# A change to a kernel

A Trainium2 kernel in Tile for eight cores. Each change is traced through the code before it is run; then its result is given, and at the end why.

## The reference

~~~python
import jax, jax.numpy as jnp
from jax import lax
import numpy as np
D_MODEL = 2048
BATCH = 1
SEQ = 256
DEPTH = 2
RET_HEADS = 8
RET_QK_DIM = D_MODEL // 16
RET_V_DIM = 2 * RET_QK_DIM
RET_QK_WIDTH = RET_HEADS * RET_QK_DIM
RET_V_WIDTH = RET_HEADS * RET_V_DIM
RET_CHUNK = 128
RET_ROT_BASE = 10000.0
SWA_HEAD_DIM = 64
SWA_Q_HEADS = D_MODEL // SWA_HEAD_DIM
SWA_KV_HEADS = 8
SWA_Q_WIDTH = SWA_Q_HEADS * SWA_HEAD_DIM
SWA_KV_WIDTH = SWA_KV_HEADS * SWA_HEAD_DIM
SWA_WINDOW = 128
SWA_BLOCK = 128
IN_SPLITS = (RET_QK_WIDTH, RET_QK_WIDTH, RET_V_WIDTH, RET_V_WIDTH,
             SWA_Q_WIDTH, SWA_KV_WIDTH, SWA_KV_WIDTH, SWA_Q_WIDTH,
             D_MODEL, D_MODEL)
IN_WIDTH = sum(IN_SPLITS)
EPS = 1e-6
kernel_name = "hybrid_retention_swa_sink_adaln"
def rms_norm(x, w):
    xf = x.astype(jnp.float32)
    y = xf * lax.rsqrt(jnp.mean(xf * xf, axis=-1, keepdims=True) + EPS)
    return (y * w.astype(jnp.float32)).astype(x.dtype)
def rotate(x, pos):
    half = x.shape[-1] // 2
    inv = 1.0 / (RET_ROT_BASE ** jnp.linspace(0.0, 1.0, half, dtype=jnp.float32))
    ang = pos[:, None] * inv[None, :]
    cos = jnp.cos(ang)[None, :, None, :]
    sin = jnp.sin(ang)[None, :, None, :]
    x1, x2 = x[..., :half], x[..., half:]
    return jnp.concatenate([x1 * cos - x2 * sin, x2 * cos + x1 * sin], axis=-1)
def retention(q, k, v):
    b, s, h, _ = q.shape
    nc = s // RET_CHUNK
    log_g = jnp.log1p(-jnp.exp2(-5.0 - jnp.arange(h, dtype=jnp.float32)))
    idx = jnp.arange(RET_CHUNK, dtype=jnp.float32)
    rel = idx[:, None] - idx[None, :]
    decay = jnp.where(rel >= 0, jnp.exp(log_g[:, None, None] * jnp.maximum(rel, 0.0)), 0.0)
    xi = jnp.exp(log_g[None, :] * (idx[:, None] + 1.0))[None, :, :, None]
    zeta = jnp.exp(log_g[None, :] * (RET_CHUNK - 1.0 - idx[:, None]))[None, :, :, None]
    g_chunk = jnp.exp(log_g * RET_CHUNK)[None, :, None, None]
    def to_chunks(t):
        return jnp.moveaxis(t.reshape(b, nc, RET_CHUNK, h, t.shape[-1]), 1, 0)
    def step(state, inp):
        qc, kc, vc = inp
        scores = jnp.einsum('bnhd,bmhd->bhnm', qc, kc) * decay
        inner = jnp.einsum('bhnm,bmhe->bnhe', scores, vc)
        cross = jnp.einsum('bnhd,bhde->bnhe', qc, state) * xi
        new_state = state * g_chunk + jnp.einsum('bmhd,bmhe->bhde', kc * zeta, vc)
        return new_state, inner + cross
    s0 = jnp.zeros((b, h, q.shape[-1], v.shape[-1]), jnp.float32)
    _, out = lax.scan(step, s0, (to_chunks(q), to_chunks(k), to_chunks(v)))
    return jnp.moveaxis(out, 0, 1).reshape(b, s, h, v.shape[-1])
def sliding_window_attention(q, k, v, sinks):
    b, s, hq, dh = q.shape
    hkv = k.shape[2]
    g = hq // hkv
    nb = s // SWA_BLOCK
    qb = q.reshape(b, nb, SWA_BLOCK, hkv, g, dh)
    def band(t):
        tb = t.reshape(b, nb, SWA_BLOCK, hkv, dh)
        prev = jnp.pad(tb, ((0, 0), (1, 0), (0, 0), (0, 0), (0, 0)))[:, :-1]
        return jnp.concatenate([prev, tb], axis=2)
    kb, vb = band(k), band(v)
    scores = jnp.einsum('bnqhgd,bnkhd->bnhgqk', qb, kb).astype(jnp.float32) * (dh ** -0.5)
    qi = jnp.arange(SWA_BLOCK)[:, None]
    ki = jnp.arange(2 * SWA_BLOCK)[None, :]
    dist = qi + SWA_BLOCK - ki
    in_window = (dist >= 0) & (dist < SWA_WINDOW)
    not_first = (jnp.arange(nb) > 0)[:, None, None]
    allowed = in_window[None] & (not_first | (ki >= SWA_BLOCK)[None])
    scores = jnp.where(allowed[None, :, None, None], scores, -jnp.inf)
    sink = sinks.astype(jnp.float32).reshape(hkv, g)[None, None, :, :, None, None]
    m = jnp.maximum(jnp.max(scores, axis=-1, keepdims=True), sink)
    p = jnp.exp(scores - m)
    probs = (p / (jnp.sum(p, axis=-1, keepdims=True) + jnp.exp(sink - m))).astype(v.dtype)
    out = jnp.einsum('bnhgqk,bnkhd->bnqhgd', probs, vb)
    return out.reshape(b, s, hq * dh)
def hybrid_layer(x, c_act, pos, norm_w, ada_w, ada_b, w_in, ret_gn_w, sinks, w_ret_o, w_swa_o, w_out):
    b, s, _ = x.shape
    shift, scale, gate = jnp.split(c_act @ ada_w + ada_b, 3, axis=-1)
    u = rms_norm(x, norm_w) * (1.0 + scale[:, None, :]) + shift[:, None, :]
    proj = u @ w_in
    offsets = []
    acc = 0
    for w in IN_SPLITS[:-1]:
        acc += w
        offsets.append(acc)
    rq, rk, rv, rg, sq, sk, sv, sg, mg_ret, mg_swa = jnp.split(proj, offsets, axis=-1)
    rq = rotate(rq.reshape(b, s, RET_HEADS, RET_QK_DIM).astype(jnp.float32), pos)
    rk = rotate(rk.reshape(b, s, RET_HEADS, RET_QK_DIM).astype(jnp.float32), pos) * (RET_QK_DIM ** -0.5)
    rv = rv.reshape(b, s, RET_HEADS, RET_V_DIM).astype(jnp.float32)
    r = retention(rq, rk, rv)
    mu = jnp.mean(r, axis=-1, keepdims=True)
    var = jnp.mean(jnp.square(r - mu), axis=-1, keepdims=True)
    r = ((r - mu) * lax.rsqrt(var + EPS)).reshape(b, s, RET_V_WIDTH)
    r = (r * ret_gn_w.astype(jnp.float32)).astype(x.dtype) * jax.nn.silu(rg)
    ret_y = r @ w_ret_o
    a = sliding_window_attention(sq.reshape(b, s, SWA_Q_HEADS, SWA_HEAD_DIM),
                                 sk.reshape(b, s, SWA_KV_HEADS, SWA_HEAD_DIM),
                                 sv.reshape(b, s, SWA_KV_HEADS, SWA_HEAD_DIM), sinks)
    swa_y = (a * jax.nn.silu(sg)) @ w_swa_o
    merged = jax.nn.sigmoid(mg_ret) * ret_y + jax.nn.sigmoid(mg_swa) * swa_y
    return x + gate[:, None, :] * (merged @ w_out)
def setup_float32(seed: int = 0) -> dict:
    key = jax.random.key(0)
    ks = jax.random.split(key, 14)
    d = D_MODEL
    f32 = jnp.float32
    nrm = lambda k, shape: jax.random.normal(k, shape, f32)
    return {
        "x": nrm(ks[0], (BATCH, SEQ, d)),
        "c": nrm(ks[1], (BATCH, d)),
        "norm_w": 1.0 + 0.02 * nrm(ks[2], (DEPTH, d)),
        "ada_w": nrm(ks[3], (DEPTH, d, 3 * d)) * (0.5 * d ** -0.5),
        "ada_b": 0.01 * nrm(ks[4], (DEPTH, 3 * d)),
        "w_in": nrm(ks[5], (DEPTH, d, IN_WIDTH)) * (d ** -0.5),
        "ret_gn_w": 1.0 + 0.02 * nrm(ks[6], (DEPTH, RET_V_WIDTH)),
        "attn_sinks": nrm(ks[7], (DEPTH, SWA_Q_HEADS)),
        "w_ret_o": nrm(ks[8], (DEPTH, RET_V_WIDTH, d)) * (RET_V_WIDTH ** -0.5),
        "w_swa_o": nrm(ks[9], (DEPTH, SWA_Q_WIDTH, d)) * (SWA_Q_WIDTH ** -0.5),
        "w_out": nrm(ks[10], (DEPTH, d, d)) * (d ** -0.5),
        "final_norm_w": 1.0 + 0.02 * nrm(ks[11], (d,)),
    }
def reference_float32(x, c, norm_w, ada_w, ada_b, w_in, ret_gn_w, attn_sinks, w_ret_o, w_swa_o, w_out, final_norm_w):
    c_act = jax.nn.silu(c)
    pos = jnp.arange(x.shape[1], dtype=jnp.float32)
    h = x
    for l in range(DEPTH):
        h = hybrid_layer(h, c_act, pos, norm_w[l], ada_w[l], ada_b[l], w_in[l], ret_gn_w[l],
                         attn_sinks[l], w_ret_o[l], w_swa_o[l], w_out[l])
    return rms_norm(h, final_norm_w)
_drawn_inputs = setup_float32
def setup_float32(seed=0):
    import zlib
    import numpy as np
    out = dict(_drawn_inputs(seed))
    spreads = {}
    factors = {'norm_w': 8.0, 'ada_b': 7.167, 'ret_gn_w': 8.0, 'attn_sinks': 8.0, 'final_norm_w': 2.909}
    for name, (base, spread) in spreads.items():
        noise = np.random.default_rng([zlib.crc32(name.encode()), seed]).standard_normal(out[name].shape)
        drawn = base * np.exp(spread * noise) if base else spread * noise
        out[name] = __import__('jax').numpy.asarray(drawn.astype(out[name].dtype))
    for name, factor in factors.items():
        out[name] = (out[name] * factor).astype(out[name].dtype)
    return out
def setup_inputs():
    return {k: jnp.asarray(v).astype(jnp.bfloat16) for k, v in setup_float32(0).items()}
def reference(**inputs):
    out = reference_float32(**{k: v.astype(jnp.float32) for k, v in inputs.items()})
    return jax.tree.map(lambda v: v.astype(jnp.bfloat16), out)
~~~

## The kernel

This version passes the check below. Parts that the changes do not touch are left out, as marked.

~~~python
import numpy as np
import concourse.bass as bass
from concourse import mybir
from concourse.replica_groups import get_cc_xor_peer_info
BF = mybir.dt.bfloat16
HF = mybir.dt.float16
F32 = mybir.dt.float32
ALU = mybir.AluOpType
ACT = mybir.ActivationFunctionType
AX = mybir.AxisListType
D = 2048
EPS = 1e-6
WINDOW = 4
def input_shard_spec():
    return {}
def _tables():
    half = 64
    inv = 1.0 / (10000.0 ** np.linspace(0.0, 1.0, half, dtype=np.float32).astype(np.float64))
    pos = np.arange(256, dtype=np.float64)
    ang = inv[:, None] * pos[None, :]
    cos = np.concatenate([np.cos(ang), np.cos(ang)], 0).astype(np.float32)
    sin = np.concatenate([np.sin(ang), -np.sin(ang)], 0).astype(np.float32)
    rot = np.concatenate([cos[:64], sin[:64]], 1)
    h = np.arange(8, dtype=np.float64)
    log_g = np.log1p(-np.exp2(-5.0 - h))
    par = np.stack([1 - h % 2, h % 2, log_g], 1).astype(np.float32)
    return rot, par
def kernel(tc, ins, outs):
    nc = tc.nc
    PS = bass.MemoryType.PSUM
# ... lines 31 to 38 left out
    with (
        tc.tile_pool(name="wt", bufs=1) as wp,
        tc.tile_pool(name="cst", bufs=1) as cp,
        tc.tile_pool(name="xch", bufs=1) as xp_,
        tc.tile_pool(name="wk", bufs=2) as kp,
        tc.tile_pool(name="vp", bufs=1) as vp,
        tc.tile_pool(name="psP", bufs=3, space=PS) as psP,
        tc.tile_pool(name="psA", bufs=4, space=PS) as psA,
        tc.tile_pool(name="psM", bufs=1, space=PS) as psM,
    ):
        hist = []
        hold = {}
        def load(dst, src):
            i = nc.sync.dma_start(out=dst, in_=src)
            if len(hist) >= WINDOW:
                tc.add_manual_dep(
                    i.ins, hist[-WINDOW].ins.name,
                    mybir.DependencyInfo(mybir.DependencyClass.Sync, mybir.DependencyReason.DATA),
                    reason="load window")
            hist.append(i)
        def load_cols(dst, mat, col0, width, kper=None, order=None):
            v = mat.rearrange("(k p) n -> p k n", p=128)
            if kper is None:
                kper = max(1, min(16, 1024 // width))
            for k0 in order or range(0, 16, kper):
                load(dst[:, k0:k0 + kper, :], v[:, k0:k0 + kper, bass.ds(sp * width + col0, width)])
        rows = cp.tile([64, 128], BF, name="rows")
        nc.vector.memset(rows[:], 0.0)
        vrow = cp.tile([32, 256], BF, name="vrow")
        nc.vector.memset(vrow[:], 0.0)
        xn = wp.tile([128, 2, 2048], BF, name="xn", tag="w_swa_o")
        xv = x.rearrange("(h p) d -> p h d", p=128)
        ident = cp.tile([128, 128], BF, name="ident")
        nc.gpsimd.memset(ident[:], 1.0)
        nc.gpsimd.affine_select(ident[:], ident[:], pattern=[[-1, 128]], compare_op=ALU.is_equal, fill=0.0, base=0, channel_multiplier=1)
        ident_h = cp.tile([128, 128], HF, name="ident_h")
# ... lines 75 to 79 left out
        warm = cp.tile([128, 1], F32, name="warm")
# ... lines 81 to 86 left out
        xo = cp.tile([128, 2, 256], BF, name="xo")
        NW, GN, AB = 6, 8, 0
        KORD = [k // 2 + 8 * (k % 2) for k in range(16)]
        sink_b = cp.tile([128, 2, 4], BF, name="sink_b")
        def vec_rows(r0, vec2d):
            nc.sync.dma_start(out=vrow[r0:r0 + vec2d.shape[0], :], in_=vec2d[:, bass.ds(sp * 256, 256)])
        ada = ins["ada_w"]
        ada_t = {}
        def load_ada(l, part):
            t = wp.tile([128, 16, 256], BF, name="ada", tag="ada%d" % (part % 2))
            load_cols(t, ada[l], part * D, 256)
            ada_t[l, part] = t
        WA, WG, WM, WO, WS, WX = {}, {}, {}, {}, {}, {}
        def load_A(l):
            w = ins["w_in"][l]
            t = wp.tile([128, 16, 896], BF, name="wA")
            load_cols(t[:, :, 256:512], w, 6144, 256, order=(0, 8, 4, 12) if l == 0 else None)
            v = w.rearrange("(k p) n -> p k n", p=128)
            for k0 in range(0, 16, 4):
# ... lines 106 to 114 left out
        def load_G(l):
            w = ins["w_in"][l]
            t = wp.tile([128, 16, 512], BF, name="wG")
            load_cols(t[:, :, 0:256], w, 4096, 256)
            load_cols(t[:, :, 256:512], w, 9216, 256)
            WG[l] = t
        def load_M(l):
            w = ins["w_in"][l]
            t = wp.tile([128, 16, 512], BF, name="wM")
            load_cols(t[:, :, 0:256], w, 11264, 256)
            load_cols(t[:, :, 256:512], w, 13312, 256)
            WM[l] = t
        def load_O(l):
            for dct, nm in ((WO, "w_ret_o"), (WS, "w_swa_o")):
                t = wp.tile([128, 16, 256], BF, name=nm)
                load_cols(t, ins[nm][l], 0, 256)
                dct[l] = t
        def load_X(l):
            t = wp.tile([128, 16, 256], BF, name="wX")
            load_cols(t, ins["w_out"][l], 0, 256)
            WX[l] = t
        SH, SC, GT = 0, 1, 2
# ... lines 137 to 141 left out
        pe_po = cp.tile([128, 3], F32, name="pe_po")
        nc.sync.dma_start(out=pe_po[:], in_=par_d[bass.ds(sp, 1), :].broadcast_to([128, 3]))
        rot = cp.tile([128, 512], F32, name="rot")
# ... lines 145 to 147 left out
        dec = cp.tile([128, 2, 128], F32, name="dec")
        mask = cp.tile([128, 256], BF, name="mask")
        load_G(0)
        frow = cp.tile([128, 256], BF, name="frow")
        t0 = wp.tile([128, 8, 256], F32, name="t0", tag="wM")
        u0 = vp.tile([128, 16, 258], HF, name="u0", tag="v")
        junk = wp.tile([128, 4, 1024], BF, name="junk", tag="wX")
# ... lines 155 to 168 left out
        ident_f = cp.tile([128, 128], F32, name="ident_f")
        nc.gpsimd.memset(ident_f[:], 1.0)
        nc.gpsimd.affine_select(ident_f[:], ident_f[:], pattern=[[-1, 128]], compare_op=ALU.is_equal, fill=0.0, base=0, channel_multiplier=1)
        ones_f = cp.tile([128, 128], F32, name="ones_f")
        nc.vector.memset(ones_f[:], 1.0)
        half_f = cp.tile([128, 1], F32, name="half_f")
        nc.vector.memset(half_f[:], 0.5)
        nhalf = cp.tile([128, 1], F32, name="nhalf")
        nc.vector.memset(nhalf[:], -0.5)
        ones_b = cp.tile([128, 1], HF, name="ones_b")
        nc.vector.memset(ones_b[:], 1.0)
        lns = cp.tile([128, 1], F32, name="lns")
        nc.vector.memset(lns[:], float(np.log(128 ** -0.5 / 64)))
        kz = []
        for l in range(2):
            t = cp.tile([128, 2, 256], HF, name="kz%d" % l)
# ... lines 185 to 187 left out
        crow = cp.tile([64, 128], F32, name="crow")
        nc.scalar.activation(crow[0:16, :], rows[0:16, :], ACT.Tanh, scale=0.5)
        nc.vector.scalar_tensor_tensor(crow[0:16, :], crow[0:16, :], 1.0, rows[0:16, :], ALU.add, ALU.mult)
        chl = cp.tile([64, 128], BF, name="chl")
# ... lines 192 to 195 left out
        cact = cp.tile([128, 16, 2], BF, name="cact")
        PW = 260
        rX = {(l, h): xp_.tile([128, 8, PW], HF, name="rX%d%d" % (l, h)) for l, h in ((1, 0), (1, 1), (2, 0))}
        rX[2, 1] = rX[1, 1]
        rR = [xp_.tile([128, 8, 2, 128], HF, name="rR%d" % h) for h in range(2)]
        rA = [xp_.tile([128, 8, 2, 128], HF, name="rA%d" % h) for h in range(2)]
        rM = [xp_.tile([128, 8, 2, 128], HF, name="rM%d" % h) for h in range(2)]
        rS = [xp_.tile([128, 8, 2], F32, name="rS%d" % i) for i in range(2)]
        sX = {(l, h): xp_.tile([128, PW], HF, name="sX%d%d" % (l, h)) for l in (1, 2) for h in range(2)}
        sR = [xp_.tile([128, 2, 128], HF, name="sR%d" % h) for h in range(2)]
        sA = [xp_.tile([128, 2, 128], HF, name="sA%d" % h) for h in range(2)]
        sM = [xp_.tile([128, 2, 128], HF, name="sM%d" % h) for h in range(2)]
        sS = [xp_.tile([128, 2], F32, name="sS%d" % i) for i in range(2)]
        rP = [xp_.tile([128, 256], HF, name="rP%d" % l) for l in range(2)]
        rQ = {(l, h): xp_.tile([128, 8, l], F32, name="rQ%d%d" % (l, h)) for l in (1, 2) for h in range(2)}
        sQ = {(l, h): xp_.tile([128, l], F32, name="sQ%d%d" % (l, h)) for l in (1, 2) for h in range(2)}
# ... lines 212 to 214 left out
        with tc.collective(replica_groups=groups, shared_outs=shared, sems=2 + 1 + 4 + 12 + 2 + 4 + 1 + 1) as cc:
            sem_i = [0]
            def gather(dst, src, pat):
                send(dst, src, pat)()
            def send(dst, src, pat):
                s = cc.sems[sem_i[0]]
                sem_i[0] += 1
                inc = cc.remote_dma_broadcast_einops(dst, src, remote_sem=s, repeat=pat)
                return lambda: cc.wait_inc(s, inc, acquire=[dst])
            P3 = "R p c -> S p R c"
            P4 = "R p a c -> S p R a c"
            vecs = cp.tile([128, 32, 2], F32, name="vecs")
            def matvec(l, part):
                ps = psM.tile([128, 2, 2], F32, name="ps_mod", tag="m")
                t = ada_t[l, part]
                for j in range(2):
                    for k in range(16):
                        nc.tensor.matmul(ps[:, j, :], lhsT=t[:, k, j * 128:(j + 1) * 128], rhs=cact[:, k, :],
                                         start=k == 0, stop=k == 15)
                r = kp.tile([128, 2], F32, name="modr")
                nc.vector.tensor_reduce(r[:], ps[:], AX.X, ALU.add)
                return r
            def bias(l, part):
                return vecs[:, AB + l * 3 + part, :]
            scw = {}
            fin = {}
            gth = {}
            def mod_scale(l, mid=None):
                r = matvec(l, SC)
                if mid:
                    mid()
                t = cp.tile([128, 2], F32, name="scw%d" % l)
                nc.vector.scalar_tensor_tensor(t[:], r[:], 1.0, bias(l, SC), ALU.add, ALU.add)
                if l == 0:
                    nc.vector.tensor_tensor(sS[0][:], t[:], vecs[:, NW + l, :], ALU.mult)
                    fin["s"] = send(rS[0][:], sS[0][:], P3)
                else:
                    nc.vector.tensor_tensor(t[:], t[:], vecs[:, NW + l, :], ALU.mult)
                scw[l] = t
            def mod_shift(l):
                r = matvec(l, SH)
                if l == 0:
                    nc.vector.tensor_tensor(sS[1][:], r[:], bias(l, SH), ALU.add)
                    gather(rS[1][:], sS[1][:], P3)
                else:
                    for j in range(2):
                        nc.vector.tensor_tensor(sX[1, 1][:, 129 * j + 128:129 * j + 129], r[:, j:j + 1],
                                                bias(l, SH)[:, j:j + 1], ALU.add)
            def mod_gate(l):
                r = matvec(l, GT)
                t = cp.tile([128, 2], F32, name="gth%d" % l)
                nc.vector.tensor_tensor(t[:], r[:], bias(l, GT), ALU.add)
                nc.vector.tensor_scalar(t[:], t[:], 0.5, None, ALU.mult)
                gth[l] = t
            clock = [0.0]
            bgs = []
            def run(gen):
                for dt in gen:
                    clock[0] += dt
                    for b in list(bgs):
                        while b[1] <= clock[0]:
                            try:
                                b[1] = max(b[1], clock[0]) + next(b[0])
                            except StopIteration:
                                bgs.remove(b)
                                break
            def back(gen, delay=0.0):
                bgs.append([gen, clock[0] + delay])
            def finish():
                for _ in bgs[0][0]:
                    pass
                bgs.pop(0)
            def finish_until(n):
                while len(bgs) > n:
                    finish()
            xT = [cp.tile([128, 2, 256], F32, name="xT%d" % l) for l in range(2)]
            def pay_x(l, h, j):
                hs = slice(h * 128, (h + 1) * 128)
                w = 129 if h == 1 else 128
                last = nc.vector.tensor_scalar(sX[l, h][:, j * w:j * w + 128], xT[l][:, j, hs], scw[l][:, j:j + 1], None, ALU.mult)
                if h == 0:
                    if j == 0:
                        tc.add_manual_dep(
                            hist[hold[1]].ins, last.ins.name,
                            mybir.DependencyInfo(mybir.DependencyClass.Sync, mybir.DependencyReason.DATA),
                            reason="exchange first")
                    gather(rX[l, h][:, :, j * w:j * w + w], sX[l, h][:, j * w:j * w + w], P3)
            def send_x(l, h):
                hs = slice(h * 128, (h + 1) * 128)
                pay = sX[l, h]
                sq = kp.tile([128, 2, 128], HF, name="sq")
                nc.scalar.activation(sq[:], xT[l][:, :, hs], ACT.Square)
                yield
                if h == 1:
                    gather(rX[l, h][:].bitcast(F32), pay[:].bitcast(F32), P3)
                ps = psM.tile([128, 1], F32, name="ps_ss", tag="m")
                for j in range(2):
                    nc.tensor.matmul(ps[:], lhsT=sq[:, j, :], rhs=ones_b[:], start=j == 0, stop=j == 1)
                nc.vector.tensor_copy(sQ[l, h][:], ps[:])
                gather(rQ[l, h][:], sQ[l, h][:], P3)
            def row(col, dst):
                dg = kp.tile([128, 2, 128], F32, name="dg")
                for j in range(2):
                    nc.vector.tensor_scalar(dg[:, j, :], ident_f[:], col[:, j:j + 1], None, ALU.mult)
                ps = psP.tile([128, 256], F32, name="ps_row", tag="p")
                nc.tensor.matmul(ps[:], lhsT=ones_f[:], rhs=dg[:].rearrange("p a b -> p (a b)"), start=True, stop=True)
                nc.scalar.copy(dst, ps[:])
            def rows_x():
                ps = psP.tile([128, 2, 256], F32, name="ps_xn", tag="p")
                for h in range(2):
                    for j in range(2):
                        nc.tensor.transpose(ps[:, h, j * 128:(j + 1) * 128], xT[1][:, j, h * 128:(h + 1) * 128], ident_f[:])
                nc.scalar.copy(xT[0][:], ps[:])
            def rows_mm(pw, h, t, ks):
                for k in ks:
                    nc.tensor.matmul(pw[:], lhsT=rM[h][:, k // 2, k % 2, :], rhs=WX[1][:, k, t * 128:(t + 1) * 128],
                                     start=k == 0, stop=k == 15)
            def rows_out(pw, h, t):
                ts = slice(t * 128, (t + 1) * 128)
                a = kp.tile([128, 2, 128], F32, name="mga", tag="f512")
                nc.vector.tensor_tensor(a[:, 0, :], pw[:], fin["g"][:, ts], ALU.mult)
                nc.vector.tensor_tensor(a[:, 0, :], a[:, 0, :], xT[0][:, h, ts], ALU.add)
                nc.scalar.activation(a[:, 1, :], a[:, 0, :], ACT.Square, accum_out=sQ[2, h][:, t:t + 1])
                nc.vector.tensor_tensor(sX[2, h][:, ts], a[:, 0, :], frow[:, ts], ALU.mult)
            def stats(l, h):
                r = rQ[l, h][:]
                ms = kp.tile([128, 1], F32, name="ms")
                nc.vector.tensor_reduce(ms[:], r.rearrange("p a b -> p (a b)"), AX.X, ALU.add)
                nc.vector.tensor_scalar(ms[:], ms[:], 1.0 / D, EPS, ALU.mult, ALU.add)
                rn = kp.tile([128, 1], F32, name="rn")
                nc.gpsimd.tensor_tensor(rn[:], ms[:], nhalf[:], ALU.pow)
                return rn
            rbc = cp.tile([128, 256], F32, name="rbc")
            def drain(gen):
                for _ in gen:
                    pass
            def recv_x(h):
                rn = stats(1, h)
                dg = kp.tile([128, 2, 128], F32, name="dg")
                nc.vector.tensor_scalar(dg[:, 0, :], ident_f[:], rn[:], None, ALU.mult)
                ps = psM.tile([128, 128], F32, name="ps_bc", tag="m")
                nc.tensor.matmul(ps[:], lhsT=ones_f[:], rhs=dg[:, 0, :], start=True, stop=True)
                nc.scalar.copy(rbc[:, h * 128:(h + 1) * 128], ps[:])
            GR = dict(sq=(WA, 256, 2, 0), rqk=(WA, 0, 2, 2), skv=(WA, 512, 1, 4), rv=(WA, 640, 2, 5),
                      rg=(WG, 0, 2, 7), sg=(WG, 256, 2, 9), mr=(WM, 0, 2, 11), ms=(WM, 256, 2, 13))
            bt = cp.tile([128, 16], F32, name="bt")
            hbt = cp.tile([128, 16], F32, name="hbt")
            L = [{}, {}]
            done = set()
            def ltile(l, name, shape, dt=HF):
                if name not in L[l]:
                    L[l][name] = vp.tile(shape, dt, name="%s%d" % (name, l), tag=name)
                return L[l][name]
            pend = {}
            def swap(l):
# ... lines 370 to 381 left out
                t = vp.tile([128, 2, 256], HF, name="blend", tag="rot_b")
# ... lines 383 to 386 left out
            def proj(l, g, h=None, chunk=4):
                W, c0, nt, ti = GR[g]
                w = W[l]
                if l == 0:
                    wd = 256 if g == "sq" else 257
                    held = []
                    for t in range(nt):
                        ps = psP.tile([128, 257], F32, name="p_" + g, tag="p")
                        for i, k in enumerate(KORD):
                            nc.tensor.matmul(ps[:, 0:wd], lhsT=w[:, k, c0 + t * 128:c0 + (t + 1) * 128], rhs=u0[:, k, 0:wd],
                                             start=i == 0, stop=i == 15)
                            if i % chunk == chunk - 1:
                                yield chunk * wd * 0.000516
                        if g == "sq":
                            held.append(ps)
                            continue
                        nc.vector.tensor_copy(bt[:, ti + t:ti + t + 1], ps[:, 256:257])
                        evac0(g, t, ps[:, 0:256])
                    if g == "sq":
                        yield held
                    return
                else:
                    wd = 129 if h == 1 else 128
                    r = rX[1, h]
                    rhs = lambda k: r[:, k // 2, (k % 2) * wd:(k % 2) * wd + wd]
                ps = psP.tile([128, nt, wd], F32, name="p_" + g, tag="p")
                for t in range(nt):
                    for i, k in enumerate(list(range(0, 16, 2)) + list(range(1, 16, 2))):
                        nc.tensor.matmul(ps[:, t, :], lhsT=w[:, k, c0 + t * 128:c0 + (t + 1) * 128], rhs=rhs(k),
                                         start=i == 0, stop=i == 15)
                        if i % chunk == chunk - 1:
                            yield chunk * wd * 0.000516
                if h == 0 and (g, 1) not in pend:
                    pend[g, 0] = ps
                else:
                    if h == 1:
                        pend[g, 1] = True
                        nc.vector.tensor_copy(bt[:, ti:ti + nt], ps[:, :, 128])
                        if g in ("mr", "ms"):
                            nc.vector.tensor_scalar(hbt[:, ti:ti + nt], ps[:, :, 128], 0.5, None, ALU.mult)
                        if (g, 0) in pend:
                            evac(l, g, 0, pend.pop((g, 0)))
                    evac(l, g, h, ps)
            def sq_bias(held):
                ps = psM.tile([128, 2], F32, name="ps_sqb", tag="m")
                for t in range(2):
                    for k in range(16):
                        nc.tensor.matmul(ps[:, t:t + 1], lhsT=WA[0][:, k, 256 + t * 128:384 + t * 128], rhs=u0[:, k, 256:257],
                                         start=k == 0, stop=k == 15)
                nc.vector.tensor_copy(bt[:, 0:2], ps[:])
                for t in range(2):
                    evac0("sq", t, held[t][:, 0:256])
            def evac0(g, t, z):
                ti = GR[g][3] + t
                b = bt[:, ti:ti + 1]
                if g == "sq":
                    hi = vp.tile([128, 256], HF, name="qhi%d" % t)
# ... lines 444 to 449 left out
                elif g == "rqk":
                    cos, sin = rot[:, 0:256], rot[:, 256:512]
                    ra = vp.tile([128, 256], F32, name="rot_a%d" % t, tag="rot_a")
                    rb = vp.tile([128, 256], F32, name="rot_b%d" % t, tag="rot_b")
# ... lines 454 to 459 left out
                elif g == "skv":
                    k = kz[0]
                    b8 = kp.tile([128, 1], F32, name="b8")
                    nc.vector.tensor_scalar(b8[:], b, 0.125, None, ALU.mult)
                    zk = kp.tile([128, 256], F32, name="zk", tag="f512")
# ... lines 465 to 469 left out
                    nc.vector.tensor_copy(k[64:128, 1, :], k[0:64, 1, :])
                elif g == "rv":
                    nc.scalar.activation(ltile(0, "rvb", [128, 2, 256])[:, t, :], z[:], ACT.Identity, bias=b)
                else:
                    hb = hbt[:, ti:ti + 1]
                    nc.vector.tensor_scalar(hb, b, 0.5, None, ALU.mult)
                    if g in ("rg", "sg"):
                        th = kp.tile([128, 256], HF, name="th", tag="th")
                        nc.scalar.activation(th[:], z[:], ACT.Tanh, scale=0.5, bias=hb)
                        nc.vector.tensor_scalar(th[:], th[:], 1.0, None, ALU.add)
                        nc.vector.scalar_tensor_tensor(ltile(0, "gate", [128, 4, 256])[:, (0 if g == "rg" else 2) + t, :],
                                                       z[:], b, th[:], ALU.add, ALU.mult)
                    else:
                        nc.scalar.activation(ltile(0, "tm", [128, 4, 256])[:, (0 if g == "mr" else 2) + t, :], z[:], ACT.Tanh,
                                             scale=0.5, bias=hb)
                if t == GR[g][2] - 1:
                    done.add((0, g, None))
            def evac(l, g, h, ps):
                W, c0, nt, ti = GR[g]
                n, cs = 128, slice(h * 128, (h + 1) * 128)
                zt = kp.tile([128, 2, 128], F32, name="z", tag="z")
                nc.vector.tensor_tensor(zt[:, 0:nt, :], ps[:, :, 0:n], rbc[:, cs].unsqueeze(1).broadcast_to([128, nt, 128]), ALU.mult)
                z = zt[:, 0:nt, :]
                def biased(out):
                    for t in range(nt):
                        nc.scalar.activation(out[:, t, :], z[:, t, :], ACT.Identity, bias=bt[:, ti + t:ti + t + 1])
                bc2 = lambda t: t.unsqueeze(1).broadcast_to([t.shape[0], 2, n])
                if g == "sq":
                    biased(ltile(1, "qs", [128, 2, 256])[:, :, cs])
                elif g == "rqk":
                    zb = kp.tile([128, 2, 128], F32, name="zb", tag="zb")
                    biased(zb)
                    cos, sin = rot[:, 0:256][:, cs], rot[:, 256:512][:, cs]
                    a = vp.tile([128, 2, n], F32, name="rot_a")
                    b = vp.tile([128, 2, n], F32, name="rot_b")
# ... lines 505 to 508 left out
                    if h != 0:
                        swap(l)
                elif g == "skv":
                    kv = ltile(l, "kv", [128, 256])
                    biased(kv[:, cs].unsqueeze(1))
                    nc.vector.tensor_scalar(kz[1][0:64, 0, cs], kv[0:64, cs], 0.125, None, ALU.mult)
                    nc.vector.tensor_scalar(kz[1][64:128, 1, cs], kv[0:64, cs], 0.125, None, ALU.mult)
                elif g == "rv":
                    biased(ltile(l, "rvb", [128, 2, 256])[:, :, cs])
                elif g in ("rg", "sg"):
                    j = 0 if g == "rg" else 2
                    th = kp.tile([128, 2, n], HF, name="th", tag="th")
                    zb = kp.tile([128, 2, 128], F32, name="zb", tag="zb")
                    biased(zb)
                    nc.scalar.activation(th[:], zb[:], ACT.Tanh, scale=0.5)
                    nc.vector.scalar_tensor_tensor(ltile(l, "gate", [128, 4, 256])[:, j:j + 2, cs], th[:], 1.0, zb[:], ALU.add, ALU.mult)
                else:
                    tm = ltile(l, "tm", [128, 4, 256])
                    j = 0 if g == "mr" else 2
                    for t in range(2):
                        nc.scalar.activation(tm[:, j + t, cs], z[:, t, :], ACT.Tanh, scale=0.5, bias=hbt[:, ti + t:ti + t + 1])
                done.add((l, g, h))
            def att(l, h):
                hs = slice(h * 128, (h + 1) * 128)
                qk, qs = L[l]["qk"], L[l]["qs"]
                n = h + 1
                gated = lambda g: (l, g, None if l == 0 else h) in done
                nk = 128 * n
                k0 = 256 - nk
                ps = psA.tile([128, 2, 128], F32, name="ps_s", tag="a")
                for i in range(n):
                    nc.tensor.matmul(ps[:, 2 - n + i, :], lhsT=qk[:, 1, i * 128:(i + 1) * 128], rhs=qk[:, 0, hs], start=True, stop=True)
                pv = psA.tile([128, 3, 128], HF, name="pv", tag="a")
# ... lines 542 to 544 left out
                st = kp.tile([128, 2, 128], HF, name="st")
# ... lines 546 to 549 left out
                mx = kp.tile([128, 4], F32, name="mx")
                pss = []
                for p in range(2):
                    pw = psA.tile([128, 2, 256], F32, name="ps_w", tag="a")
                    nc.tensor.matmul(pw[:, :, 0:nk], lhsT=ident[:], rhs=mask[:, k0:].unsqueeze(1).broadcast_to([128, 2, nk]),
                                     start=True, stop=False)
                    if l == 0:
                        for e in range(2):
                            for i in range(2):
                                nc.tensor.matmul(pw[:, e, 0:nk], lhsT=qs[:, 2 * p + e, hs], rhs=kz[l][:, i, 0:nk],
                                                 start=False, stop=i == 1 and e == 1)
                    else:
                        nc.tensor.matmul(pw[:, :, 0:nk], lhsT=qs[:, p, hs], rhs=kz[l][:, :, 0:nk], start=False, stop=True)
                    nc.vector.tensor_reduce(mx[:, 2 * p:2 * p + 2], pw[:, :, 0:nk], AX.X, ALU.max)
                    pss.append(pw)
                    yield 0.3
                nm = kp.tile([128, 4], F32, name="nm")
                nc.vector.tensor_tensor(mx[:], mx[:], sink_b[:, l, :], ALU.max)
                nc.vector.tensor_scalar(nm[:], mx[:], -1.0, None, ALU.mult)
                es = kp.tile([128, 4], F32, name="es")
                nc.vector.tensor_tensor(es[:], sink_b[:, l, :], nm[:], ALU.add)
                den = kp.tile([128, 4], F32, name="den")
                pb = kp.tile([128, 4, 256], HF, name="pb")
# ... lines 573 to 576 left out
                pr = psA.tile([128, 256], F32, name="pr", tag="a")
                for i in range(n):
                    nc.tensor.matmul(pr[:], lhsT=st[:, 2 - n + i, :], rhs=L[l]["vv%d" % i][:, 64:320], start=i == 0, stop=i == n - 1)
                bn = kp.tile([128, 6], F32, name="bn")
                nc.vector.bn_stats(bn[:], pr[:])
                mv = kp.tile([128, 2], F32, name="mv")
                nc.vector.bn_aggr(mv[:], bn[:])
                gn = kp.tile([128, 1], F32, name="gn")
                nc.vector.tensor_scalar(gn[:], mv[:, 1:2], 4.0, EPS / 1024, ALU.mult, ALU.add)
                nc.gpsimd.tensor_tensor(gn[:], gn[:], nhalf[:], ALU.pow)
                ro = kp.tile([128, 256], HF, name="ro", tag="b256")
# ... lines 588 to 592 left out
                pt = psA.tile([128, 4, 2, 128], HF, name="pt_p", tag="a")
# ... lines 594 to 597 left out
                pT = kp.tile([128, 4, 2, 128], HF, name="pT")
                nc.vector.tensor_copy(pT[:, 0:2, 0:n, :], pt[:, 0:2, 0:n, :])
                nc.scalar.copy(pT[:, 2:4, 0:n, :], pt[:, 2:4, 0:n, :])
                pt = psA.tile([128, 2, 128], HF, name="pt_r", tag="a")
# ... lines 602 to 604 left out
                po = psA.tile([128, 4, 64], F32, name="po", tag="a")
# ... lines 606 to 608 left out
                ao = kp.tile([128, 4, 64], HF, name="ao", tag="b256")
# ... lines 610 to 617 left out
                pa = psA.tile([128, 2, 128], HF, name="pt_a", tag="a")
# ... lines 619 to 624 left out
            def oproj(l, h):
                hs = slice(h * 128, (h + 1) * 128)
                tm = L[l]["tm"]
                for t in range(2):
                    po = psP.tile([128, 2, 128], F32, name="po2", tag="p")
                    for i, (w, r) in enumerate(((WO[l], rR[h]), (WS[l], rA[h]))):
                        for k in range(16):
                            nc.tensor.matmul(po[:, i, :], lhsT=w[:, k, t * 128:(t + 1) * 128], rhs=r[:, k // 2, k % 2, :],
                                             start=k == 0, stop=k == 15)
                            if k % 4 == 3:
                                yield 0.264
                    a = kp.tile([128, 2, 128], F32, name="mga", tag="f512")
                    nc.vector.scalar_tensor_tensor(a[:], tm[:, t::2, hs], 1.0, po[:], ALU.add, ALU.mult)
                    nc.vector.tensor_tensor(sM[h][:, t, :], a[:, 0, :], a[:, 1, :], ALU.add)
                    if (l, h) == (1, 1):
                        gather(rM[h][:, :, t, :], sM[h][:, t, :], P3)
                if (l, h) != (1, 1):
                    gather(rM[h][:], sM[h][:], P4)
            def wout(l, h):
                hs = slice(h * 128, (h + 1) * 128)
                for t in range(2):
                    pw = psP.tile([128, 128], F32, name="pw", tag="p")
                    for k in range(16):
                        nc.tensor.matmul(pw[:], lhsT=WX[l][:, k, t * 128:(t + 1) * 128], rhs=rM[h][:, k // 2, k % 2, :],
                                         start=k == 0, stop=k == 15)
                        if k % 4 == 3:
                            yield 0.264
                    nc.vector.scalar_tensor_tensor(xT[l + 1][:, t, hs], pw[:], gth[l][:, t:t + 1], xT[l][:, t, hs], ALU.mult, ALU.add)
                    pay_x(l + 1, h, t)
            def prologue():
                ms = cp.tile([128, 2], F32, name="ms0")
                ms4 = cp.tile([128, 2, 2], F32, name="ms4")
                for q in range(2):
                    xq = xn[:, :, q * 1024:(q + 1) * 1024]
                    nc.scalar.activation(junk[:, q, :], xq[:, 0, :], ACT.Square, accum_out=ms4[:, 0, q:q + 1])
                    nc.vector.scalar_tensor_tensor(junk[:, 2 + q, :], xq[:, 1, :], 1.0, xq[:, 1, :], ALU.mult, ALU.mult,
                                                   accum_out=ms4[:, 1, q:q + 1])
                nc.vector.tensor_tensor(ms[:], ms4[:, :, 0], ms4[:, :, 1], ALU.add)
                nc.vector.tensor_scalar(ms[:], ms[:], 1.0 / D, EPS, ALU.mult, ALU.add)
                rn0 = cp.tile([128, 2], F32, name="rn0")
                nc.gpsimd.tensor_tensor(rn0[:], ms[:], nhalf[:].broadcast_to([128, 2]), ALU.pow)
                pxs = [psA.tile([128, 4, 2, 128], BF, name="px", tag="a") for g in range(4)]
                for h, q in ((1, 0), (0, 0), (1, 1), (0, 1)):
                    for k in range(8 * q, 8 * q + 8):
                        nc.tensor.transpose(pxs[k // 4][:, k % 4, h, :], xn[:, h, k * 128:(k + 1) * 128], ident[:])
                ps_c = psM.tile([128, 64], BF, name="ps_c", tag="m")
                nc.tensor.transpose(ps_c[:], chl[:], ident[0:64, 0:64])
                nc.vector.tensor_copy(cact[:].rearrange("p k t -> p t k"), ps_c[:].rearrange("p (t k) -> p t k", t=2)[:, :, 0:16])
                def vectors():
                    ps_v = psP.tile([128, 2, 32], BF, name="ps_v", tag="p")
                    for j in range(2):
                        nc.tensor.transpose(ps_v[:, j, :], vrow[:, j * 128:(j + 1) * 128], ident[0:32, 0:32])
                    nc.vector.tensor_copy(vecs[:].rearrange("p a j -> p j a"), ps_v[:])
                dg = kp.tile([128, 2, 128], F32, name="dg")
                for h in range(2):
                    nc.vector.tensor_scalar(dg[:, h, :], ident[:], rn0[:, h:h + 1], None, ALU.mult)
                mod_scale(0, vectors)
                ps = psP.tile([128, 2, 128], F32, name="ps_bc0", tag="p")
                nc.tensor.matmul(ps[:], lhsT=ones_f[:], rhs=dg[:], start=True, stop=True)
                nc.scalar.copy(junk[:, 0, :], pxs[3][:].rearrange("p k h n -> p (k h n)"))
                nc.scalar.copy(rbc[:], ps[:].rearrange("p a b -> p (a b)"))
                ps_w = psP.tile([128, 512], F32, name="ps_warm", tag="p")
                for i in range(2):
                    nc.tensor.matmul(ps_w[:], lhsT=ident[:], rhs=xn[:, 0, 0:512], start=True, stop=True)
                for e, g, src in ((nc.vector, 2, pxs[2][:].rearrange("p k h n -> p k (h n)")),
                                  (nc.gpsimd, 3, junk[:, 0, :].rearrange("p (k n) -> p k n", k=4))):
                    e.tensor_tensor(t0[:, 4 * g - 8:4 * g - 4, :], src,
                                    rbc[:].unsqueeze(1).broadcast_to([128, 4, 256]), ALU.mult)
                def modulate(k):
                    r = rS[0][:, k // 2, k % 2:k % 2 + 1]
                    if k < 8:
                        px = pxs[k // 4][:, k % 4, :, :].rearrange("p h n -> p (h n)")
                        nc.vector.scalar_tensor_tensor(u0[:, k, 0:256], px, r, rbc[:], ALU.mult, ALU.mult)
                    else:
                        nc.scalar.activation(u0[:, k, 0:256], t0[:, k - 8, :], ACT.Copy, scale=r)
                fin["s"]()
                for k in KORD[:8]:
                    modulate(k)
                mod_shift(0)
                for k in KORD[8:]:
                    modulate(k)
                nc.vector.tensor_copy(u0[:, :, 256], rS[1][:].rearrange("p a b -> p (a b)"))
                nc.scalar.copy(rot[64:128, 0:256], rot[0:64, 0:256])
                nc.scalar.activation(rot[64:128, 256:512], rot[0:64, 256:512], ACT.Copy, scale=-1.0)
                for held in proj(0, "sq"):
                    pass
                sq_bias(held)
                pv = nc.gpsimd.partition_id()
                nc.gpsimd.tensor_copy(xo[:], xn[:, :, bass.ds(pv * 256, 256)])
                nc.gpsimd.memset(mask[:], 0.0)
                nc.gpsimd.affine_select(mask[:], mask[:], pattern=[[-1, 256]], compare_op=ALU.is_ge, fill=-1e30,
                                        base=128, channel_multiplier=1)
                nc.gpsimd.affine_select(mask[:], mask[:], pattern=[[1, 256]], compare_op=ALU.is_ge, fill=-1e30,
                                        base=-1, channel_multiplier=-1)
                ex = kp.tile([128, 2, 128], F32, name="ex", tag="f512")
                nc.gpsimd.iota(ex[:], pattern=[[-128, 2], [1, 128]], base=128, channel_multiplier=-1,
                               allow_small_or_imprecise_dtypes=True)
                nc.gpsimd.affine_select(ex[:, 1, :], ex[:, 1, :], pattern=[[1, 128]], compare_op=ALU.is_ge, fill=0.0,
                                        base=0, channel_multiplier=-1)
                nc.scalar.activation(dec[:], ex[:], ACT.Exp, scale=pe_po[:, 2:3], bias=lns[:])
                nc.gpsimd.affine_select(dec[:, 1, :], dec[:, 1, :], pattern=[[1, 128]], compare_op=ALU.is_ge, fill=0.0,
                                        base=0, channel_multiplier=-1)
            def program():
                late_loads()
                for g in ("rqk", "skv", "rv"):
                    run(proj(0, g))
                back(att(0, 0), 1.5)
                back(att(0, 1), 5.5)
                run(proj(0, "rg"))
                run(proj(0, "sg"))
                px = psP.tile([128, 2, 2, 128], BF, name="pxo", tag="p")
                for j in range(2):
                    for h in range(2):
                        nc.tensor.transpose(px[:, j, h, :], xo[:, h, j * 128:(j + 1) * 128], ident[:])
                nc.vector.tensor_copy(xT[0][:].rearrange("p j (h n) -> p j h n", h=2), px[:])
                mod_gate(0)
                run(proj(0, "mr"))
                run(proj(0, "ms"))
                finish_until(0)
                run(oproj(0, 0))
                run(oproj(0, 1))
                mod_scale(1)
                run(wout(0, 0))
                g = send_x(1, 0)
                next(g)
                mod_shift(1)
                drain(g)
                run(wout(0, 1))
                g1 = send_x(1, 1)
                next(g1)
                def qv1(g, h):
                    gen = proj(1, g, h)
                    if g == "sq":
                        for i in range(6):
                            clock[0] += next(gen)
                            if i == 1 and h == 0:
                                drain(g1)
                                rows_x()
                        recv_x(h)
                    run(gen)
                for g, h in (("sq", 0), ("rqk", 0), ("sq", 1), ("rqk", 1), ("skv", 0), ("skv", 1), ("rv", 0), ("rv", 1)):
                    qv1(g, h)
                back(att(1, 0), 2)
                back(att(1, 1), 6)
                for g in ("rg", "sg"):
                    for h in range(2):
                        run(proj(1, g, h))
                run(proj(1, "mr", 1))
                mod_gate(1)
                run(proj(1, "ms", 1))
                gr = cp.tile([128, 256], F32, name="grow")
                row(gth[1], gr[:])
                fin["g"] = gr
                run(proj(1, "mr", 0))
                run(proj(1, "ms", 0))
                finish_until(0)
                run(oproj(1, 0))
                run(oproj(1, 1))
            def ending():
                ot = [wp.tile([128, 8, 256], BF, name="ot", tag=("wG", "wM")[h]) for h in range(2)]
                def scale(eng, h, rn, q, p0=0, p1=128):
                    qs = slice(2 * q, 2 * q + 2)
                    if eng:
                        nc.scalar.activation(ot[h][p0:p1, qs], rX[2, h][p0:p1, qs, 0:256], ACT.Copy, scale=rn[p0:p1])
                    else:
                        nc.vector.tensor_scalar(ot[h][p0:p1, qs], rX[2, h][p0:p1, qs, 0:256], rn[p0:p1], None, ALU.mult)
                def store(eng, h, c0, c1, p0=0, p1=128):
                    eng.dma_start(out=out[h * 128 + p0:h * 128 + p1, c0:c1],
                                  in_=ot[h][p0:p1].rearrange("p a b -> p (a b)")[:, c0:c1])
                pw = [psP.tile([128, 128], F32, name="pwr", tag="p") for t in range(2)]
                for t in range(2):
                    rows_mm(pw[t], 0, t, range(16))
                    rows_out(pw[t], 0, t)
                got_q = send(rQ[2, 0][:], sQ[2, 0][:], P3)
                got_x = send(rX[2, 0][:, :, 0:256], sX[2, 0][:, 0:256], P3)
                pw = [psA.tile([128, 128], F32, name="pwr", tag="a") for t in range(2)]
                for t in range(2):
                    for b in range(2):
                        rows_mm(pw[t], 1, t, range(b, 16, 2))
                rows_out(pw[0], 1, 0)
                got_x1 = [send(rX[2, 1][:, :, 0:128], sX[2, 1][:, 0:128], P3)]
                got_q()
                rn = stats(2, 0)
                rows_out(pw[1], 1, 1)
                got_q = send(rQ[2, 1][:], sQ[2, 1][:], P3)
                got_x1.append(send(rX[2, 1][:, :, 128:256], sX[2, 1][:, 128:256], P3))
                got_x()
                for q in range(4):
                    scale(q % 2, 0, rn, q)
                    store(nc.sync, 0, q * 512, q * 512 + 512)
                got_q()
                rn = stats(2, 1)
                for g in got_x1:
                    g()
                for q in (0, 3, 1, 2):
                    scale(q == 3, 1, rn, q)
                for q in (0, 1, 3, 2):
                    store(nc.sync, 1, q * 512, q * 512 + 512)
            with tc.manual_schedule(engines={mybir.EngineType.PE, mybir.EngineType.Pool, mybir.EngineType.DVE, mybir.EngineType.Activation}):
# ... lines 824 to 829 left out
~~~

## The check

Each version is built for the chip and then run in the instruction-level simulator with its race detector on. The run must end, and the outputs must be finite and agree with the reference within bounds. A version can fail by a data race, a semaphore race, a deadlock, NaN or inf, wrong values, a read of memory that it has not written, or a refusal by the build. The simulator fills memory that was never written with NaN and refuses most reads of bytes that still belong to an earlier tile. Tile gives a tile its slot at its first write; tiles of one tag take their slots in the order in which the code first writes them, while other ready work may be reordered; a deadlock over slots is found when the kernel is built.

## Change 1, to the kernel above

~~~diff
--- before.py
+++ after.py
@@ -293,7 +293,7 @@
                 w = 129 if h == 1 else 128
                 last = nc.vector.tensor_scalar(sX[l, h][:, j * w:j * w + 128], xT[l][:, j, hs], scw[l][:, j:j + 1], None, ALU.mult)
                 if h == 0:
-                    if j == 0:
+                    if j == 1:
                         tc.add_manual_dep(
                             hist[hold[1]].ins, last.ins.name,
                             mybir.DependencyInfo(mybir.DependencyClass.Sync, mybir.DependencyReason.DATA),
@@ -684,7 +684,7 @@
                 nc.scalar.copy(junk[:, 0, :], pxs[3][:].rearrange("p k h n -> p (k h n)"))
                 nc.scalar.copy(rbc[:], ps[:].rearrange("p a b -> p (a b)"))
                 ps_w = psP.tile([128, 512], F32, name="ps_warm", tag="p")
-                for i in range(2):
+                for i in range(4):
                     nc.tensor.matmul(ps_w[:], lhsT=ident[:], rhs=xn[:, 0, 0:512], start=True, stop=True)
                 for e, g, src in ((nc.vector, 2, pxs[2][:].rearrange("p k h n -> p k (h n)")),
                                   (nc.gpsimd, 3, junk[:, 0, :].rearrange("p (k n) -> p k n", k=4))):
@@ -754,12 +754,14 @@
                 next(g1)
                 def qv1(g, h):
                     gen = proj(1, g, h)
-                    if g == "sq":
-                        for i in range(6):
+                    if (g, h) == ("sq", 0):
+                        for i in range(3):
                             clock[0] += next(gen)
-                            if i == 1 and h == 0:
-                                drain(g1)
-                                rows_x()
+                        drain(g1)
+                        rows_x()
+                    elif g == "rqk":
+                        for i in range(3):
+                            clock[0] += next(gen)
                         recv_x(h)
                     run(gen)
                 for g, h in (("sq", 0), ("rqk", 0), ("sq", 1), ("rqk", 1), ("skv", 0), ("skv", 1), ("rv", 0), ("rv", 1)):
~~~

### Trace

1. The diff, hunk by hunk.
 - `pay_x`: the `add_manual_dep` on load `hist[hold[1]]` moves from the j=0 write of `sX[1, 0]` to the j=1 write.
 - `prologue`: the `ps_warm` loop (psP, tag "p", one bank) goes from 2 to 4 matmuls.
 - `qv1`, sq branch: it now holds only for ("sq", 0). It takes 3 `next(gen)` instead of 6, with `drain(g1)` and `rows_x()` after the third instead of the second, and no `recv_x`.
 - `qv1`, new rqk branch: 3 `next(gen)`, then `recv_x(h)`. This touches `rbc`, `dg`, psM tag "m" and `rQ[1, h]`.

2. The held load. `wout(0, 0)` calls `pay_x(1, 0, t)` for t=0 and then t=1, and `if h == 0` with l=1 occurs only there. So the block still runs once, with `last` now the t=1 `tensor_scalar`.
 Could the load wait on an instruction that needs that same load? The t=1 write needs `pw` from `WX[0][:, k, 128:256]`, `rM[0]`, `gth[0][:, 1:2]`, `xT[0]` and `scw[1]`. The t=0 write needs the same tiles. `load_X` calls `load_cols(t, ins["w_out"][l], 0, 256)` with kper = 1024 // 256 = 4, so each DMA brings columns 0:256 for four k, and t=1 needs no DMA that t=0 did not need.
 The psP slot for the second `pw` frees an earlier tile of tag "p" whose readers are in `oproj` or `wout`, none of them waiting on a later load. `late_loads` and the place where `hold` is set are left out. On the printed lines, the set of loads needed is identical, so no cycle is added.

3. The warm matmuls. For i = 0..3 each writes `ps_w[:]`, [128, 512] fp32 = 2048 bytes, exactly one bank, with `start=True, stop=True`. Each overwrites, and no printed line reads `ps_w`. Operands `ident` and `xn[:, 0, 0:512]` are already read by the transposes before.
 Do two more writes into one bank collide? All come from TensorE with a full 128-row tile, and the Trainium skill says matmuls start and complete in program order, with collisions arising between engines or row tiles. No second engine touches this bank meanwhile. Closed.

4. `drain(g1)` one chunk later. `g1 = send_x(1, 1)` was advanced once, past the Square. Draining emits the gather of `sX[1, 1]` to `rX[1, 1]`, the `ps_ss` matmuls and the gather of `rQ[1, 1]`.
 Before the drain, PE now issues 3 chunks of `proj(1, "sq", 0)`, that is 12 matmuls of t=0 with `r = rX[1, 0]` and wd = 128. Those read only `rX[1, 0]`, gathered in `pay_x`, so nothing before the drain needs what it sends. The semaphores are taken by `sem_i[0] += 1` in trace order, and the order of sends is the same: rX then rQ of (1, 1). Every core runs this same code, so indices match. No semaphore is reused.

5. PSUM slots of tag "p" (3) through the new order. sq/0 takes one and is held in `pend["sq", 0]`. `ps_xn` takes a second and is freed by `nc.scalar.copy(xT[0][:], ps[:])`. rqk/0 takes the third and is held. sq/1 takes the slot of `ps_xn`.
 After sq/1's matmuls, `evac(1, "sq", 0, ...)` and `evac(1, "sq", 1, ps)` read their tiles and free two. rqk/1 then takes one. The most held at once is three. `recv_x` uses psM tag "m", bufs=1: `ps_ss` is consumed by `tensor_copy` before `ps_bc`, and `ps_bc` by `scalar.copy`. In rqk/1, `recv_x(1)` comes after 3 chunks, and its bank is free by then. No deadlock from slots on these lines.

6. Now `rbc`, whose writer moved. Its writers: in the prologue `nc.scalar.copy(rbc[:], ...)` puts layer 0's rn0 into all 256 columns. Then `recv_x(h)` does `nc.scalar.copy(rbc[:, h * 128:(h + 1) * 128], ps[:])` for layer 1. Its layer-1 reader is `evac`: `nc.vector.tensor_tensor(zt[:, 0:nt, :], ps[:, :, 0:n], rbc[:, cs]...)`.
 Which reader comes before which writer? By trip:
 - ("sq", 0): `h == 0 and (g, 1) not in pend`, so `pend["sq", 0] = ps`. No read of `rbc`.
 - ("rqk", 0): 3 chunks, `recv_x(0)` writes columns 0:128. The end stores `pend["rqk", 0]`.
 - ("sq", 1): neither branch of `qv1` matches, so only `run(gen)`. At the end h == 1, so `evac(1, "sq", 0, pend.pop(...))` reads columns 0:128, which are right, and then `evac(1, "sq", 1, ps)` reads columns 128:256.
 - ("rqk", 1): 3 chunks, then `recv_x(1)` writes columns 128:256.
 So the sq/1 evacuation is traced before `recv_x(1)`. Before the change, `recv_x(1)` ran inside the sq/1 branch at i=5, ahead of that `evac`.

7. Does Tile repair the order? It tracks accesses in the order traced: the read of columns 128:256 depends on the last earlier writer, the prologue's copy, and `recv_x(1)` becomes a later write that must follow it. The bytes are written, the tile is live and the accesses are ordered. So there is no race, no NaN and no read of unwritten memory; the data are layer 0's normalisers. The remaining groups, from rqk on, are evacuated after `recv_x(1)` and are right.

8. Size of the effect. `evac` for sq writes `qs[:, :, 128:256]` as ps · rbc + bias. The right factor is 1/rms of the layer-1 input, and the factor used is 1/rms of `x`, close to 1.
 `norm_w` carries a factor 8, so projections are about 8. `ret_gn_w` also carries 8, so r · silu(rg) is of order 25, and the layer adds gate (about 0.3) times something of order 20. The rms after layer 0 is several times 1. The layer-1 queries of tokens 128 to 255 are thus several times too large, while keys are right.

9. Could softmax hide it? With q and k near 8 and head dimension 64, scores have a spread near 64, so many rows are close to one-hot and the argmax survives a positive scale. But the gap between the two top scores averages about 20, so a modest share of rows has a gap of a few units. For those, probabilities like 0.7/0.3 become nearly 1/0.
 Rough rms change of attention output on these tokens: around a tenth. The sink and the bias, which do not scale along, shift too. This passes through `w_swa_o` and `w_out` into half the output rows, giving a relative error of several percent. fp16 holds queries of this size, so nothing overflows. The bounds are not stated, so a loose bound could let it through, though that is unlikely.

10. Forecast. Hunks one and two close, and so do the slots and semaphores. The certain fault is `evac(1, "sq", 1, ps)` using layer 0's `rbc[:, 128:256]`. It is silent and finite, so wrong values are expected. The remaining doubt is how far the peaked softmax damps the error.

Verdict before the run: it gives wrong values (chance of passing: 9 in 100).

### Result

The version gave wrong values.

~~~text
AssertionError: relative error 1.003341e-01 > 2e-2
assert 0.10033413999324743 < 0.02
~~~

## Trying a fix

Step 6 of the trace found the fault. The message's relative error, 0.1003 against the bound 2e-2, matches the wrong queries of tokens 128 to 255. `recv_x(1)` must precede the `evac` calls of ("sq", 1); `recv_x(0)` may stay in ("rqk", 0), so only the branch condition changes.

~~~diff
--- before.py
+++ after.py
@@ -760,5 +760,5 @@
                         drain(g1)
                         rows_x()
-                    elif g == "rqk":
+                    elif (g, h) in (("rqk", 0), ("sq", 1)):
                         for i in range(3):
                             clock[0] += next(gen)
~~~

`recv_x(1)` now comes after three of the eight chunks of ("sq", 1), so both halves of `rbc` hold layer 1's factors before the first `evac`. The gather of `rQ[1, 1]` is already issued in ("sq", 0). Tag "m" gains no tile and tag "p" still holds at most three. The failed run ended without a race or a deadlock, so a second fault would have to be a further numerical one, which no printed line suggests. Chance of passing: 95 in 100.

The patched version passed the check.

The run confirms that moving `recv_x(1)` into ("sq", 1) cures the fault; the patched version was not run on a chip. It gives up the deferral for h=1: `recv_x(1)` now follows three chunks, against six before the change. Any later chunk before the generator ends would also do. "must precede the `evac` calls" is too wide: `evac(1, "sq", 0, ...)` reads columns 0:128 only. No run tested the other hunks alone.

## Why change 1 failed

The rule comes from the code: each half of `rbc` must be rewritten by `recv_x(h)` before the first layer-1 `evac` that reads it, and both sq evacuations fall at the end of ("sq", 1). Before the change, `recv_x(h)` in the `g == "sq"` branch, ahead of `run(gen)`, protected them. A chip would give wrong values too, since the program itself encodes the stale operand (not run).

The trace in hindsight. The forecast was right. Steps 6 and 7 decided it and hold: step 6 listed the four trips, and step 7 showed why nothing reorders the read. The sizes in steps 8 and 9 are estimates: "around a tenth" was said of the attention output and "several percent" of the result, and the measured final error was larger than the latter. The run does not tell how much the softmax damps. Step 2 rested partly on the left-out `late_loads`. The doubt of step 9 about a loose bound is settled by the bound in the message. The failing version reached the comparison, so no deadlock or race stopped it first, and the patched version passed with the other hunks in place.

To carry over. When a change moves the call that refreshes a shared tile such as `rbc`, list, for each column half, the first reader in traced order, including evacuations deferred inside a generator, because Tile will faithfully order a read before the late write and deliver the old contents.
